# A change to a kernel

A Trainium2 kernel in Tile. Each change is traced through the code before it is run; then its result is given, and at the end why.

## The inputs

From the reference program:

~~~python
D_MODEL = 1024
BATCH = 1
SEQ = 512
DEPTH = 2
A_HEADS = 8
A_HEAD_DIM = 64
IDX_HEADS = 8
IDX_DIM = 64
TOPK_MAX = 256
B_HEADS = 8
Q_RANK = 256
KV_RANK = 128
NOPE_DIM = 64
ROPE_DIM = 32
V_DIM = 64
ROPE_THETA = 10000.0
NUM_BUCKETS = 32
MAX_DISTANCE = 128
D_FF = 2816
CONV_WIDTH = 3
Q_BLOCK = 128
LN_EPS = 1e-5
RMS_EPS = 1e-6
DEEPNORM_ALPHA = (2 * DEPTH) ** 0.25
DEEPNORM_BETA = (8 * DEPTH) ** -0.25
A_WIDTH = A_HEADS * A_HEAD_DIM
B_WIDTH = B_HEADS * V_DIM
SPLIT_SIZES = (A_WIDTH, A_WIDTH, A_WIDTH, IDX_HEADS * IDX_DIM, IDX_DIM, IDX_HEADS,
               Q_RANK, KV_RANK, ROPE_DIM, D_MODEL, D_MODEL)
IN_WIDTH = sum(SPLIT_SIZES)
CHUNK = 64
N_A_LAYERS = DEPTH // 2
N_B_LAYERS = DEPTH - N_A_LAYERS
RET_HEADS = 8
RET_QK_DIM = D_MODEL // RET_HEADS
RET_V_DIM = 2 * RET_QK_DIM
RET_QK_WIDTH = RET_HEADS * RET_QK_DIM
RET_WIDTH = RET_HEADS * RET_V_DIM
RET_IN_WIDTH = 2 * RET_QK_WIDTH + 2 * RET_WIDTH
DIFF_HEADS = 8
DIFF_V_DIM = 2 * DIFF_HEAD_DIM
EPS = 1e-6
def setup_inputs(seed=0):
    out = dict(first_inputs(seed))
    for name, value in second_inputs(seed + 1).items():
        if name != "x":
            out[name + "_2"] = value
    return out
def setup_inputs(seed=0):
    import zlib
    import numpy as np
    out = dict(_drawn_inputs(seed))
    spreads = {}
    factors = {'rel_bias': 8.0,
     'b_ada': 4.835,
     'q_norm_g': 8.0,
     'kv_norm_g': 8.0,
     'conv_b': 8.0,
     'kv_norm_2': 3.154,
     'lam_q2_2': 25.488,
     'lam_k2_2': 200.0,
     'sub_norm_b_2': 119.314,
     'lam_k1_2': 4.104}
    for name, (base, spread) in spreads.items():
        noise = np.random.default_rng([zlib.crc32(name.encode()), seed]).standard_normal(out[name].shape)
        drawn = base * np.exp(spread * noise) if base else spread * noise
        out[name] = jnp.asarray(drawn.astype(out[name].dtype))
    for name, factor in factors.items():
        out[name] = (out[name] * factor).astype(out[name].dtype)
    return out
~~~

## The kernel

This version passes the check below. Parts that the changes do not touch are left out, as marked.

~~~python
import math
from contextlib import ExitStack
import numpy as np
import concourse.bass as bass
import concourse.tile as tile
from concourse import mybir
from concourse._compat import with_exitstack
F32 = mybir.dt.float32
F32R = mybir.dt.float32r
I32 = mybir.dt.int32
BF16 = mybir.dt.bfloat16
AF = mybir.ActivationFunctionType
ALU = mybir.AluOpType
P = 128
S = 512
D = 1024
KD = D // P
NT = S // P
DEPTH = 2
HEADS = 8
D_FF = 2816
NF = D_FF // P
BUCKETS = 32
TOPK = 128
# ... lines 25 to 31 stand in the diff
_VECS = [("c", KD)]
for _l in range(DEPTH):
    _VECS += [(f"b_ada{_l}", 48), (f"ln1_g{_l}", KD), (f"ln1_b{_l}", KD), (f"ln2_g{_l}", KD), (f"ln2_b{_l}", KD),
              (f"qn{_l}", 2), (f"kvn{_l}", 1), (f"cw{_l}", 6 * NF), (f"cb{_l}", 2 * NF)]
_VECS += [("pre0", KD), ("pre1", KD), ("kvnorm", KD), ("sub", 1), ("relb", 16)]
# ... lines 37 to 46 left out
def _constants():
# ... lines 48 to 51 left out
    tri = np.zeros((P, S), f)
# ... lines 53 to 57 left out
    thr = _t5_thresholds()
# ... lines 59 to 66 left out
    dec = np.zeros((HEADS, P, S))
    e = np.arange(S)[None, :] - r[:, None]
    for h in range(HEADS):
        dec[h] = np.where(e >= 0, np.exp(np.maximum(e, 0) * gam[h]), 0.0) * (P ** -0.5)
    out["decay"] = dec.astype(f)
# ... lines 72 to 76 left out
    tabs = [np.concatenate([np.cos(anga)] * 2), np.concatenate([-np.sin(anga), np.sin(anga)]),
            np.concatenate([np.cos(angb)] * 4), np.concatenate([-np.sin(angb), np.sin(angb)] * 2)]
    out["rope2"] = np.stack(tabs).astype(f)
    return out
@with_exitstack
def kernel_body(ctx: ExitStack, tc: tile.TileContext, A: dict, out: bass.AP, upto=99, probe=None):
    nc = tc.nc
    const = ctx.enter_context(tc.tile_pool(name="const", bufs=1))
    wp = ctx.enter_context(tc.tile_pool(name="wp", bufs=RING))
    big = ctx.enter_context(tc.tile_pool(name="big", bufs=8))
    mid = ctx.enter_context(tc.tile_pool(name="mid", bufs=1))
    tiny = ctx.enter_context(tc.tile_pool(name="tiny", bufs=24))
    psum = ctx.enter_context(tc.tile_pool(name="psum", bufs=2, space=bass.MemoryType.PSUM))
    dram = ctx.enter_context(tc.tile_pool(name="dram", bufs=1, space=bass.MemoryType.DRAM))
    count = [0]
# ... lines 92 to 98 stand in the diff
        return m_t(shape, dt, "d")
    def from_dram(src, n=S, tag="d"):
        t = m_t(tag=tag)
        nc.sync.dma_start(t[:, :n], src)
# ... lines 103 to 109 stand in the diff
    banks = {"pj": 3, "lg": 2, "tr": 2, "po": 1}
    def ps_t(shape=(P, S), tag="pj"):
        return psum.tile(list(shape), F32, tag=tag, name=nm(tag), bufs=banks[tag])
    def all_banks():
        t = [ps_t(tag=tag) for tag in ("tr", "tr", "pj", "pj", "pj", "lg", "lg", "po")]
# ... lines 115 to 137 stand in the diff
    act = nc.scalar.activation
    vts = nc.vector.tensor_scalar
    vtt = nc.vector.tensor_tensor
    stt = nc.vector.scalar_tensor_tensor
    def f(ap):
        return ap.bitcast(F32)
    def split_sb(src, hi, lo):
        act(hi, src, AF.Copy)
        vtt(lo, src, f(hi), op=ALU.subtract)
    def split_new(src, tag="t"):
        n = src.shape[-1]
        hi, lo = m_t(dt=F32R, tag=tag)[:, :n], m_t(dt=F32R, tag=tag)[:, :n]
        split_sb(src, hi, lo)
        return hi, lo
    def mm3(ps, parts, start=True, stop=True):
        n = 3 * len(parts)
        i = 0
        for a, b in ((0, 2), (0, 3), (1, 2)):
# ... lines 156 to 164 stand in the diff
        return hi, lo
    def proj_T(hT, w, n=P):
        ps = ps_t()
        mm3(ps[:n], [(w[0][:, k * n:(k + 1) * n], w[1][:, k * n:(k + 1) * n], hT[0][k // 4][:, k % 4, :],
                      hT[1][k // 4][:, k % 4, :]) for k in range(KD)])
        return ps
    def proj_g(hT, src, done):
        w, ps = wload(src), ps_t()
        for n, (a, b) in enumerate(((0, 0), (0, 1), (1, 0))):
            for k in range(KD):
                nc.tensor.matmul(ps, lhsT=w[a][:, k * P:(k + 1) * P], rhs=hT[b][k // 4][:, k % 4, :],
                                 start=n == 0 and k == 0, stop=n == 2 and k == KD - 1)
            yield
        done(ps)
    def proj_first(hT, srcs, by_k=False):
        ws, pss = [wload(src) for src in srcs], [ps_t() for _ in srcs]
        for g in range(2):
            for w, ps in zip(ws, pss):
                t = slice(0, S) if by_k else slice(g * 256, (g + 1) * 256)
                ks = range(4 * g, 4 * g + 4) if by_k else range(KD)
                mm3(ps[:, t], [(w[0][:, k * P:(k + 1) * P], w[1][:, k * P:(k + 1) * P], hT[0][k // 4][:, k % 4, t],
                                hT[1][k // 4][:, k % 4, t]) for k in ks],
                    start=not by_k or g == 0, stop=not by_k or g == 1)
        return pss
    def cload(name, src, shape, dt=F32):
# ... lines 190 to 192 left out
    ident = cload("ident", A["ident"], [P, P])
    vec = cload("vec", A["vec"], [P, NV])
    small = cload("small", A["small"], [P, 4])
    tri = cload("tri", A["tri"], [P, S])
    def V(name):
        o, w = VOFF[name]
        return vec[:, o:o + w]
# ... lines 200 to 205 left out
    def rows(src, n):
        return bass.AP(tensor=src.tensor, offset=src.offset, ap=[[0, P], [1, n]])
    def rsqrt(var, eps, n, mul=1.0):
        v = s_t([P, 4])
        vts(v[:, :n], var, mul, eps, op0=ALU.mult, op1=ALU.add)
        r = s_t([P, 4])
        nc.gpsimd.tensor_tensor(r[:, :n], v[:, :n], mhalf[:, :n], op=ALU.pow)
        return r
    silu_c = const.tile([P, KD], F32, tag="silu_c", name="silu_c")
    act(silu_c, V("c"), AF.Silu)
    mod = {}
    def mod_acc(l, i, out):
        acc = [m_t(tag="acc"), m_t(tag="acc")]
        for k in range(KD):
            src = A["w_ada"][l, k * P:(k + 1) * P, i * D:(i + 1) * D]
# ... lines 221 to 237 left out
    def mod_cols(l, i):
        acc = []
        yield from mod_acc(l, i, acc)
        ps = ps_t([P, KD, 2])
        col_sums(ps, acc)
        r = const.tile([P, KD], F32, tag=f"mod{i}", name=nm("mod"))
        vtt(r, ps[:, :, 0], V(f"b_ada{l}")[:, i * KD:(i + 1) * KD], op=ALU.add)
        mod[l, i] = r
    def mod_row(l, i, scale):
        acc = []
# ... lines 248 to 260 left out
        mod[l, i] = d[0]
    def to_T(z, tt, outs):
        for q in range(2):
            ps = ps_t([P, 4, P], "tr")
            for k in range(4):
                nc.tensor.transpose(ps[:, k, :], z[q][:, k * P:(k + 1) * P], ident)
            cols = slice(tt * P, (tt + 1) * P)
            for a, b, hT in outs:
# ... lines 269 to 281 stand in the diff
    def position_tables():
        pI = m_t(dt=I32)
        nc.sync.dma_start(pI, rows(A["positions"], S))
# ... lines 285 to 287 left out
        vtt(rI, pI, pI[:, 0:1].to_broadcast([P, S]), op=ALU.subtract)
# ... lines 289 to 296 left out
        for turn, add in ((0.25, math.pi / 2), (0.0, 0.0)):
# ... lines 298 to 313 left out
    def rel_bias(rel):
# ... lines 315 to 317 left out
        vts(dl, dl, 8.0, None, op0=ALU.mult)
        dh, dr = [s_t([P, 8]).bitcast(F32R) for _ in range(2)]
        nc.vector.tensor_copy(dh, dl)
        vtt(dr, dl, f(dh), op=ALU.subtract)
        tabs = [m_t([P, 4, P], F32R) for _ in range(2)]
        zero = m_t([P, 4, P], tag="ada")
        nc.vector.memset(zero, 0.0)
        for t, d in zip(tabs, (dh, dr)):
            nc.vector.tensor_copy(t, zero)
            for g in range(4):
# ... lines 328 to 334 stand in the diff
        for s in range(S // 16):
            n = (s // 8 + 1) * P
            ps = ps_t(tag="lg")
            for g in range(4):
                m = m_t(dt=F32R, tag="pT")
                vts(m[:, :n], rel[:, :n], thr[:, s * 4 + g:s * 4 + g + 1], None, op0=ALU.is_le)
# ... lines 341 to 349 left out
    def softmax_rows(ps, mask, n, scale, l=None):
# ... lines 351 to 363 left out
    def p_to_T(p, i, pT):
        ps = ps_t([P, 4, P], "tr")
# ... lines 366 to 368 left out
        for g in range(i // 2 + 1):
            m = min(2, i + 1 - 2 * g)
            hi, lo = [t[:, :m, c] for t in pT[g]]
            src = ps[:, 2 * g:2 * g + m, :]
            act(hi, src, AF.Copy)
            vtt(lo, src, f(hi), op=ALU.subtract)
    def attend(prep, vst, mask, scale, y, tick):
        units = [(h, i) for h in range(HEADS) for i in range(NT)]
        qk, soft, pT, po, masks = {0: prep(0)}, {}, {}, {}, {}
        for n in range(-2, len(units) + 6):
# ... lines 379 to 398 left out
            if 0 <= n - 5 < len(units) and units[n - 5][1] % 2:
# ... lines 400 to 410 left out
                if g == 1:
# ... lines 412 to 415 left out
                    vtt(y[h // 2][(h % 2) * 64:(h % 2) * 64 + 64], po[h][0:64], t[0:64], op=ALU.add)
            if n >= 0:
                tick()
    def v_stack(vst, ps, tt):
        for g in range(2):
            src = ps[:, g * 256:(g + 1) * 256].rearrange("p (h d) -> p h d", h=4)
            act(vst[g][:, tt, :, 0, :], src, AF.Copy)
            vtt(vst[g][:, tt, :, 1, :], src, f(vst[g][:, tt, :, 0, :]), op=ALU.subtract)
    def new_vst():
        return [b_t([P, 4, 4, 2, 64]) for _ in range(2)]
    def mixer(l, hT, tabs):
        cosr, sinr = tabs
        if probe:
            probe("@misc", None)
        bg.tick(2)
        ps, *ps_iq = proj_first(hT, [A["w_in"][l, c] for c in (0, 4, 5)], by_k=l == 0)
        ik = m_t(dt=F32R), m_t(dt=F32R)
        for o in (0, 64):
            act(ik[0][o:o + 64], ps[0:64], AF.Copy)
            vtt(ik[1][o:o + 64], ps[0:64], f(ik[0][o:o + 64]), op=ALU.subtract)
        ms = m_t()
        act(ms[64:128], ps[64:128], AF.Copy)
        psw = ps_t([P, NT, 32], "tr")
        for tt in range(NT):
            nc.tensor.transpose(psw[:, tt, :], ms[64:96, tt * P:(tt + 1) * P], ident[64:96, 64:96])
# ... lines 441 to 443 left out
        vtt(t1[64:80], ms[64:80], cosr[64:80], op=ALU.mult)
        vtt(t2[64:80], ps[96:112], sinr[64:80], op=ALU.mult)
        vtt(t1[64:80], t1[64:80], t2[64:80], op=ALU.add)
        t3, t4 = m_t(), m_t()
        vtt(t3[96:112], ms[96:112], cosr[96:112], op=ALU.mult)
        vtt(t4[96:112], ps[64:80], sinr[96:112], op=ALU.mult)
        vtt(t3[96:112], t3[96:112], t4[96:112], op=ALU.subtract)
        nc.sync.dma_start(t1[80:96], t3[96:112])
        krt = m_t(dt=F32R)
        kr = krt[0:32], krt[32:64]
        split_sb(t1[64:96], kr[0], kr[1])
        if probe:
            probe(f"kr{l}", f(kr[0]))
        def norm_T(psl, gname, width, tick):
            raw = []
            for ps in psl:
                r = m_t()
                act(r, ps, AF.Copy)
                raw.append(r)
            n = len(raw)
            rT = []
            ss = s_t([P, 4 * n])
            for i, r in enumerate(raw):
                ps = ps_t([P, NT, P], "tr")
# ... lines 468 to 482 left out
            for i, o in enumerate(rT):
# ... lines 484 to 486 left out
                for tt in range(NT):
                    nc.tensor.transpose(ps[:, tt, :], o[:, tt, :], ident)
                g = V(gname)[:, i:i + 1]
                nf = m_t([P, NT, P])
                act(nf, ps, AF.Copy, scale=g)
                hi, lo = d_t(dt=F32R), d_t(dt=F32R)
                split_sb(nf.rearrange("p a b -> p (a b)"), hi, lo)
                res.append((hi, lo))
                tick()
            return res
        bg.tick(2)
        if probe:
            probe("@idx", None)
        sc = [None] + [m_t() for _ in range(3)]
        for j in range(4):
            bg.tick(3)
            ps = ps_iq[j] if j < 2 else proj_T(hT, wload(A["w_in"][l, 4 + j]))
            iq = m_t(dt=F32R), m_t(dt=F32R)
            act(iq[0], ps, AF.Copy)
            vtt(iq[1], ps, f(iq[0]), op=ALU.subtract)
            for h in (2 * j, 2 * j + 1):
                hr = slice((h % 2) * 64, (h % 2) * 64 + 64)
                for i in range(1, NT):
# ... lines 510 to 515 left out
                    if h == 0:
                        vts(sc[i][:, :n], r[:, :n], iw[:, i, 0:1], None, op0=ALU.mult)
                    else:
                        stt(sc[i][:, :n], r[:, :n], iw[:, i, h:h + 1], sc[i][:, :n], op0=ALU.mult, op1=ALU.add)
        sel = [tri[:, S - P:]]
        for i in range(1, NT):
            sel.append(const.tile([P, (i + 1) * P], BF16, tag=f"sel{i}", name=nm("sel")))
        def topk():
            for i in range(1, NT):
                n = (i + 1) * P
                vtt(sc[i][:, i * P:n], sc[i][:, i * P:n], tri[:, S - P:], op=ALU.add)
                if probe:
                    probe(f"sc{l}_{i}", sc[i][:, :n])
            for _ in range(TOPK // 8):
                for i in range(1, NT):
                    n = (i + 1) * P
                    m8 = s_t([P, 8])
                    nc.vector.max(m8, sc[i][:, :n])
                    nc.vector.match_replace(sc[i][:, :n], m8, sc[i][:, :n], TAKEN)
                    yield
            for i in range(1, NT):
                n = (i + 1) * P
                vts(sel[i], sc[i][:, :n], 0.1 * TAKEN, NEG, op0=ALU.is_gt, op1=ALU.mult)
        feed = Feed()
        def gate(j, a, out):
            def done(ps):
                th = m_t()
                act(th, ps, AF.Tanh, scale=0.5)
                out[j] = spill(th)
            return proj_g(hT, A["w_in"][l, 20 + 2 * j + a], done)
        ta, tb = {}, {}
        feed.add(*[gate(j, 0, ta) for j in range(KD)])
# ... lines 548 to 554 stand in the diff
            probe("@norm", None)
        w = wload(A["w_in"][l, 1])
        psk = proj_T(hT, w)
# ... lines 558 to 564 stand in the diff
        cq = norm_T(psq, f"qn{l}", 256, tick_t)
# ... lines 566 to 572 stand in the diff
            probe("@mla", None)
        yb = {}
        wv = wload(A["w_uv"][l], S)
        vst = new_vst()
        for tt in range(NT):
            ps = ps_t()
            c = slice(tt * P, (tt + 1) * P)
            mm3(ps, [(ckv[0][:, c], ckv[1][:, c], wv[0][:, :S], wv[1][:, :S])])
            v_stack(vst, ps, tt)
        wr = [wload(A["w_uqr"][l, a], S) for a in range(2)]
# ... lines 583 to 596 left out
        def prep_b(h):
# ... lines 598 to 622 left out
        def va():
            vsa.extend(new_vst())
            for g in range(2):
                pv = [ps_t([P, 2, 256]) for _ in range(2)]
                ws = [wload(A["w_in"][l, 16 + 2 * g + kk]) for kk in range(2)]
                for tt in range(NT):
                    c = slice(tt * P, (tt + 1) * P)
                    mm3(pv[tt // 2][:, tt % 2, :],
                        [(hT[0][k // 4][:, k % 4, c], hT[1][k // 4][:, k % 4, c],
                          ws[k // 4][0][:, k % 4 * 256:(k % 4 + 1) * 256],
                          ws[k // 4][1][:, k % 4 * 256:(k % 4 + 1) * 256]) for k in range(KD)])
                    yield
                for tt in range(NT):
                    src = pv[tt // 2][:, tt % 2, :].rearrange("p (h d) -> p h d", h=4)
                    act(vsa[g][:, tt, :, 0, :], src, AF.Copy)
                    vtt(vsa[g][:, tt, :, 1, :], src, f(vsa[g][:, tt, :, 0, :]), op=ALU.subtract)
        qka = {}
        def qk_a(j):
            qka[j] = []
            for a in range(2):
                def done(ps):
                    t = m_t(dt=F32R), m_t(dt=F32R)
                    act(t[0], ps, AF.Copy)
# ... lines 646 to 654 stand in the diff
            probe("@dsa", None)
        def branch(a, y, done):
            hi, lo = b_t(), b_t()
            for j in range(4):
                split_sb(y[j], hi[:, j, :], lo[:, j, :])
            for jj in range(4):
                w = wload(A["w_branch"][l, a, jj])
                for j in range(2):
                    ps = ps_t()
                    mm3(ps, [(w[0][:, (j * 4 + k) * P:(j * 4 + k + 1) * P], w[1][:, (j * 4 + k) * P:(j * 4 + k + 1) * P],
                              hi[:, k, :], lo[:, k, :]) for k in range(4)])
                    done(2 * jj + j, ps)
                    yield
        ya = {}
        mb = {}
        def done_b(j, ps):
# ... lines 671 to 677 stand in the diff
            feed.until(lambda: len(qka.get(j, [])) == 2)
            hr = slice(o * 64, o * 64 + 64)
            return [(t[0][hr], t[1][hr]) for t in qka[j]]
        def mask_a(h, i):
            n = (i + 1) * P
            b = d_t()[:, :n]
            nc.scalar.dma_start(b, bias_d[h, i * P:n, :n])
# ... lines 685 to 691 stand in the diff
        bg.flush()
        if probe:
            for j in range(4):
# ... lines 695 to 700 stand in the diff
            vtt(th, th, m, op=ALU.add)
# ... lines 702 to 734 stand in the diff
        c = const.tile([P, KD], F32, tag="aff_b", name=nm("aff_b"), bufs=2)
        stt(a, sc, 1.0, g, op0=ALU.add, op1=ALU.mult)
# ... lines 737 to 743 stand in the diff
            for n, (a, b) in enumerate(((0, 0), (0, 1), (1, 0))):
                for q in range(2):
# ... lines 746 to 755 stand in the diff
            consume(tt, pss[tt])
    def rms_scale(z, x):
        ss = s_t([P, 2])
        for q in range(2):
            act(m_t(), x[q], AF.Square, accum_out=ss[:, q:q + 1])
# ... lines 761 to 768 stand in the diff
    rel, cosr, sinr = position_tables()
    xin = []
    for g in range(2):
        t = b_t([P, 2, D], F32)
        nc.sync.dma_start(t, A["x"][g * 256:(g + 1) * 256].rearrange("(j p) c -> p j c", p=P))
        xin.append(t)
    bg.add(rel_bias(rel))
    xT = [b_t(dt=F32) for _ in range(2)]
    for tt in range(NT):
        for q in range(2):
            ps = ps_t([P, 4, P], "tr")
# ... lines 780 to 785 left out
    for q in range(2):
        acc = wp.tile([P, 2, S], F32, tag="hi", name=nm("acc"))
        for kk in range(4):
            t = b_t([P, 2, 2, S], F32)
            for j in range(2):
                k = 2 * kk + j
                src = A["w_ada"][0, k * P:(k + 1) * P, 0:2 * D].rearrange("p (s h c) -> p s h c", s=2, h=2)
# ... lines 793 to 799 left out
    for q in range(2):
# ... lines 801 to 803 left out
        ps = ps_t([P, 8, 2])
# ... lines 805 to 808 left out
        vts(t[:, 1, :], t[:, 1, :], 1.0, None, op0=ALU.add)
        ab.append(t)
    hT = new_hT()
    for q in range(2):
        for k in range(4):
            x = xT[q][:, k, :]
            if k % 2:
                act(x, x, AF.Identity, scale=ab[q][:, 1, k:k + 1], bias=ab[q][:, 0, k:k + 1])
            else:
                vts(x, x, ab[q][:, 1, k:k + 1], ab[q][:, 0, k:k + 1], op0=ALU.mult, op1=ALU.add)
            split_sb(x, hT[0][q][:, k, :], hT[1][q][:, k, :])
    if probe:
        probe("hT", f(hT[0][0][:, 0, :]))
        probe("cosr", cosr)
        probe("sinr", sinr)
# ... lines 824 to 851 stand in the diff
        if l + 1 < DEPTH:
            bg.add(mod_cols(l + 1, 0), mod_cols(l + 1, 1))
        if probe:
            probe("@up", None)
        first = proj_first(hT, [A["w_up"][l, c] for c in range(3)])
        for j in range(NF):
            uu = []
            for a_ in range(2):
                bg.tick()
                c = 2 * j + a_
                ps = first[c] if c < 3 else proj_T(hT, wload(A["w_up"][l, c]))
                u = m_t(tag="l")
                act(u, ps, AF.Identity, scale=cw[:, 3 * c + 2:3 * c + 3], bias=cb[:, c:c + 1])
                for d in (1, 2):
                    stt(u[:, d:], ps[:, :S - d], cw[:, 3 * c + 2 - d:3 * c + 3 - d], u[:, d:], op0=ALU.mult,
                        op1=ALU.add)
                uu.append(u)
            act(uu[0], uu[0], AF.Silu)
            vtt(aT[j], uu[0], uu[1], op=ALU.mult)
        if probe:
            probe(f"aT{l}", aT[0])
        bg.flush()
        g2 = mod[l, 5]
        if l + 1 < DEPTH:
            sh1, sc1 = mod[l + 1, 0], mod[l + 1, 1]
        if probe:
            probe("@down", None)
# ... lines 879 to 901 stand in the diff
        t1, t2 = m_t(tag="acc"), m_t(tag="ada")
        vtt(t1, ps, cos, op=ALU.mult)
        for o in range(0, P, 2 * half):
            vtt(t2[o:o + half], ps[o + half:o + 2 * half], sin[o:o + half], op=ALU.mult)
            vtt(t2[o + half:o + 2 * half], ps[o:o + half], sin[o + half:o + 2 * half], op=ALU.mult)
        vtt(t1, t1, t2, op=ALU.add)
        hi, lo = m_t(dt=F32R), m_t(dt=F32R)
        split_sb(t1, hi, lo)
        return hi, lo
    cos2 = [const.tile([P, S], F32, tag=f"rope{i}", name=nm("rope2")) for i in range(2)]
    for i in range(2):
# ... lines 913 to 951 stand in the diff
            mm3(o, [(sT[0][:, j, c], sT[1][:, j, c], vh[j // 2][0][:, j % 2, :], vh[j // 2][1][:, j % 2, :])
                    for j in range(i + 1)])
# ... lines 954 to 973 stand in the diff
        pB = bcast_row(post)
        def consume(tt, ps):
            ss = s_t([P, 2])
            for q in range(2):
                act(m_t(), ps[q], AF.Square, accum_out=ss[:, q:q + 1])
            tot = s_t([P, 1])
            vtt(tot, ss[:, 0:1], ss[:, 1:2], op=ALU.add)
            r = rsqrt(tot, RMS_EPS, 1, mul=1.0 / D)
            z = []
            for q in range(2):
                t, x = m_t(), from_dram(xr[tt][q])
                stt(t, ps[q], r[:, 0:1], pB[q], op0=ALU.mult, op1=ALU.mult)
                vtt(t, t, x, op=ALU.add)
                z.append(t)
            done(tt, z)
        out_proj(lhs, src, nk, consume)
# ... lines 990 to 1003 stand in the diff
    if upto <= 4:
        return
    if probe:
        probe("@diff", None)
    cos3 = [const.tile([P, S], F32, tag=f"rope{i}", name=nm("rope3")) for i in range(2)]
    for i in range(2):
        nc.sync.dma_start(cos3[i], A["rope2"][2 + i])
    blk = const.tile([P, S], F32, tag="tri", name="blk")
    nc.sync.dma_start(blk, A["blk"])
    lamb = m_t([P, 4, 64])
    nc.sync.dma_start(lamb.rearrange("p a d -> p (a d)"), rows(A["lam"], 256))
    pr = m_t([P, 2, 64])
    vtt(pr, lamb[:, 0::2, :], lamb[:, 1::2, :], op=ALU.mult)
    sm = s_t([P, 2])
# ... lines 1018 to 1024 left out
    go, ready = {}, {}
    def prep_d(h):
# ... lines 1027 to 1035 left out
        ps = ps_t([P, NT, P], "tr")
        for tt in range(NT):
# ... lines 1038 to 1044 left out
        def gate(ps):
            act(gt, ps, AF.Tanh, scale=0.5)
            stt(gt, gt, 1.0, ps, op0=ALU.add, op1=ALU.mult)
        yield from proj_g(hq, A["w_b"][h, 3], gate)
        ready[h] = k, q, v, gt
    def rows_d(h, i):
        k, q, _, _ = ready[h]
# ... lines 1052 to 1062 left out
        stt(cf, recip(s1), nlam, s0, op0=ALU.mult, op1=ALU.mult)
# ... lines 1064 to 1067 left out
        ps = ps_t([P, 2, 2, P], "po")
# ... lines 1069 to 1081 left out
        vtt(ss, ss, r0, op=ALU.mult)
        vtt(ss, ss, r0, op=ALU.mult)
        r = rsqrt(ss, RMS_EPS, NT, mul=1.0 / P)
        vtt(r, r, r0, op=ALU.mult)
        ps = ps_t([P, NT, P], "tr")
# ... lines 1087 to 1091 left out
        go[h] = spill(g)
    feed = Feed()
    feed.add(*[prep_d(h) for h in range(HEADS)])
    units = [(h, i) for h in range(HEADS) for i in range(NT)]
    soft, pT, state = {}, {}, {}
    for n in range(len(units) + 8):
# ... lines 1098 to 1103 left out
        if 0 <= n - 2 < len(units):
            h, i = units[n - 2]
            if i % 2 == 0:
                pT[h, i // 2] = new_pT(i // 2)
            p_to_T(soft.pop(n - 2), i, pT[h, i // 2])
        if 0 <= n - 4 < len(units) and units[n - 4][1] % 2:
            h, i = units[n - 4]
            values_d(h, i // 2, pT.pop((h, i // 2)))
        if 0 <= n - 5 < len(units) and units[n - 5][1] == 3:
            finish_d(units[n - 5][0])
        feed.tick(3)
    if probe:
        probe("gob0", go[0])
    def store(tt, z):
        for q in range(2):
            nc.sync.dma_start(out[tt * P:(tt + 1) * P, q * S:(q + 1) * S], z[q])
    if probe:
        probe("@outb", None)
    normed_out(lambda k: split_new(from_dram(go[k]), "pT"), lambda k: A["w_out_b"][k * P:(k + 1) * P], HEADS, A["post"][1], store)
_IN_W = [512, 512, 512, 512, 64, 8, 256, 128, 32, D, D]
def _cols(w, cols):
    w = w[:, cols]
    return np.ascontiguousarray(w.reshape(-1, P, w.shape[1]).transpose(1, 0, 2).reshape(P, -1))
def _layout(x):
    a = {}
    o = np.concatenate([[0], np.cumsum(_IN_W)])
    qa, ka, va, iq, ik, iw, cq, ckv, kr, ga, gb = [np.arange(o[i], o[i + 1]) for i in range(11)]
    misc = np.concatenate([ik, kr[:16], iw, iw, kr[16:], kr[16:]])
    tiles = [misc, ckv, cq[:P], cq[P:]] + [iq[j * P:(j + 1) * P] for j in range(4)]
# ... lines 1133 to 1158 left out
    up = []
# ... lines 1160 to 1222 left out
~~~

## The check

Each version is built for the chip and then run in the instruction-level simulator with its race detector on. The run must end, and the outputs must be finite and agree with the reference within bounds. A version can fail by a data race, a semaphore race, a deadlock, NaN or inf, wrong values, a read of memory that it has not written, or a refusal by the build. The simulator fills memory that was never written with NaN and refuses most reads of bytes that still belong to an earlier tile. Tile gives a tile its slot at its first write; tiles of one tag take their slots in the order in which the code first writes them, while other ready work may be reordered; a deadlock over slots is found when the kernel is built.

## Change 1, to the kernel above

~~~diff
--- before.py
+++ after.py
@@ -25,7 +25,9 @@
 ALPHA = (2 * DEPTH) ** 0.25
 LN_EPS = 1e-5
 RMS_EPS = 1e-6
-RAW, RING = 2, 3
+RAW, RING = 3, 4
+RET = 1.5
+TOP0, TOP1, FB, FA, HOLD = 3, 1.2, 1, 0.8, 2
 NEG = -1e30
 TAKEN = -1e38
 LAMBDA_INIT = 0.8 - 0.6 * math.exp(-0.3 * (DEPTH - 1))
@@ -92,7 +94,7 @@
     def nm(s):
         count[0] += 1
         return f"{s}_{count[0]}"
-    slots = {"t": 20, "l": 5, "pT": 10, "d": 8, "ada": 4, "acc": 2}
+    slots = {"t": 14, "l": 5, "pT": 10, "d": 8, "ada": 4, "acc": 2}
     def m_t(shape=(P, S), dt=F32, tag="t"):
         return mid.tile(list(shape), dt, tag=tag, name=nm(tag), bufs=slots[tag])
     def d_t(shape=(P, S), dt=F32):
@@ -103,7 +105,7 @@
         return t[:, :n] if n < S else t
     def spill(t):
         d = dram.tile([P, S], F32, name=nm("keep"))
-        nc.gpsimd.dma_start(d, t)
+        nc.sync.dma_start(d, t)
         return d
     def b_t(shape=(P, 4, S), dt=F32R):
         return big.tile(list(shape), dt, tag="b", name=nm("b"))
@@ -115,23 +117,26 @@
         return [t[2 * i:2 * i + 2] for i in range(NT)]
     class Feed:
         def __init__(self):
-            self.q = []
+            self.q, self.due = [], 0.0
         def add(self, *gens):
             self.q += gens
         def tick(self, n=1):
-            while n and self.q:
+            self.due += n
+            while self.due >= 1 and self.q:
                 try:
                     next(self.q[0])
-                    n -= 1
+                    self.due -= 1
                 except StopIteration:
                     self.q.pop(0)
+            if not self.q:
+                self.due = 0.0
         def until(self, done):
             while not done():
                 assert self.q
-                self.tick()
+                self.tick(1 - self.due)
         def flush(self):
             while self.q:
-                self.tick()
+                self.tick(1)
     bg = Feed()
     def s_t(shape):
         return tiny.tile(list(shape), F32, tag="s", name=nm("s"))
@@ -156,9 +161,12 @@
             for p in parts:
                 nc.tensor.matmul(ps, lhsT=p[a], rhs=p[b], start=start and i == 0, stop=stop and i == n - 1)
                 i += 1
-    def wload(src, n=1024):
+    def wload(src, n=1024, cols=None):
         raw = wp.tile([P, 1024], F32, tag="raw", name=nm("raw"), bufs=RAW)
         nc.sync.dma_start(raw[:, :n], src)
+        if cols:
+            for q in range(2):
+                vtt(raw[:, q * S:(q + 1) * S], raw[:, q * S:(q + 1) * S], cols[q], op=ALU.mult)
         hi = wp.tile([P, 1024], F32R, tag="hi", name=nm("hi"))
         lo = wp.tile([P, 1024], F32R, tag="lo", name=nm("lo"))
         split_sb(raw[:, :n], hi[:, :n], lo[:, :n])
@@ -269,13 +277,8 @@
                 hf = m_t([P, 4, P], tag="l")
                 for k in range(4):
                     c = q * 4 + k
-                    if k % 2:
-                        act(hf[:, k, :], ps[:, k, :], AF.Identity, scale=a[:, c:c + 1],
-                            bias=0.0 if b is None else b[:, c:c + 1])
-                    elif b is None:
-                        vts(hf[:, k, :], ps[:, k, :], a[:, c:c + 1], None, op0=ALU.mult)
-                    else:
-                        vts(hf[:, k, :], ps[:, k, :], a[:, c:c + 1], b[:, c:c + 1], op0=ALU.mult, op1=ALU.add)
+                    act(hf[:, k, :], ps[:, k, :], AF.Identity, scale=a[:, c:c + 1],
+                        bias=0.0 if b is None else b[:, c:c + 1])
                 split_sb(hf, hT[0][q][:, :, cols], hT[1][q][:, :, cols])
     def new_hT():
         return [b_t(), b_t()], [b_t(), b_t()]
@@ -328,7 +331,7 @@
                 for q in range(4):
                     c = g * 32 + q * 8
                     nc.vector.tensor_copy(t[q * 32:(q + 1) * 32, g, c:c + 8], f(d)[q * 32:(q + 1) * 32, :])
-        thr = const.tile([P, P], F32, tag="thr", name="thr")
+        thr = m_t([P, P], tag="ada")
         for q in range(4):
             r = slice(q * 32, (q + 1) * 32)
             vts(thr[r], rel[r, q::4], small[r, 0:1], None, op0=ALU.subtract)
@@ -548,7 +551,7 @@
         top = Feed()
         top.add(topk())
         def tick_t():
-            top.tick(6)
+            top.tick(TOP0)
             feed.tick(3)
             bg.tick(1)
         if probe:
@@ -558,7 +561,7 @@
         psq = []
         for c in (2, 3):
             bg.tick(2)
-            top.tick(3)
+            top.tick(TOP0 / 2)
             w = wload(A["w_in"][l, c])
             psq.append(proj_T(hT, w))
         ckv = norm_T([psk], f"kvn{l}", 128, tick_t)[0]
@@ -566,7 +569,7 @@
         if probe:
             probe(f"ckv{l}", f(ckv[0]))
             probe(f"cq{l}", f(cq[0][0]))
-        while feed.q or top.q:
+        while feed.q:
             tick_t()
         bg.flush()
         if probe:
@@ -646,9 +649,13 @@
                     vtt(t[1], ps, f(t[0]), op=ALU.subtract)
                     qka[j].append(t)
                 yield from proj_g(hT, A["w_in"][l, 8 + 2 * j + a], done)
-        feed.add(*[gate(j, 1, tb) for j in range(KD)], va(), qk_a(0))
-        attend(prep_b, vst, lambda h, i: (tri[:, S - (i + 1) * P:], None), 96 ** -0.5, yb, feed.tick)
+        feed.add(*[gate(j, 1, tb) for j in range(KD - HOLD)], va(), qk_a(0))
+        def tick_b():
+            feed.tick(FB)
+            top.tick(TOP1)
+        attend(prep_b, vst, lambda h, i: (tri[:, S - (i + 1) * P:], None), 96 ** -0.5, yb, tick_b)
         feed.flush()
+        top.flush()
         if probe:
             for j in range(4):
                 probe(f"yb{l}_{j}", yb[j])
@@ -671,7 +678,7 @@
             th = from_dram(tb[j], tag="t")
             stt(th, th, 1.0, ps, op0=ALU.add, op1=ALU.mult)
             mb[j] = spill(th)
-        feed.add(qk_a(1), qk_a(2), qk_a(3), branch(1, yb, done_b))
+        feed.add(qk_a(1), qk_a(2), qk_a(3), *[gate(j, 1, tb) for j in range(KD - HOLD, KD)], branch(1, yb, done_b))
         bg.add(mod_row(l, 2, 0.5), mod_cols(l, 3), mod_cols(l, 4))
         def prep_a(h):
             j, o = divmod(h, 2)
@@ -685,7 +692,7 @@
             nc.gpsimd.tensor_tensor(b[:, :n], b[:, :n], sel[i], op=ALU.add)
             return b[:, :n], b
         def tick_a():
-            feed.tick(1)
+            feed.tick(FA)
             bg.tick(1)
         attend(prep_a, vsa, mask_a, 0.125, ya, tick_a)
         feed.flush()
@@ -695,6 +702,7 @@
                 probe(f"ya{l}_{j}", ya[j])
             probe("@gate", None)
         merged = [b_t() for _ in range(4)]
+        gT = bcast_row(mod[l, 2], "t")
         def done_a(j, ps):
             th, m = from_dram(ta[j]), from_dram(mb[j])
             stt(th, th, 1.0, ps, op0=ALU.add, op1=ALU.mult)
@@ -702,33 +710,40 @@
             split_sb(th, merged[j // 4 * 2][:, j % 4, :], merged[j // 4 * 2 + 1][:, j % 4, :])
         for _ in branch(0, ya, done_a):
             pass
-        return [(merged[j // 4 * 2][:, j % 4, :], merged[j // 4 * 2 + 1][:, j % 4, :]) for j in range(KD)]
-    def bcast_row(src):
-        return [from_dram(rows(src[q * S:(q + 1) * S], S)) for q in range(2)]
-    def residual(xo, y, gB):
+        return [(merged[j // 4 * 2][:, j % 4, :], merged[j // 4 * 2 + 1][:, j % 4, :]) for j in range(KD)], gT
+    def bcast_row(src, tag="d"):
+        return [from_dram(rows(src[q * S:(q + 1) * S], S), tag=tag) for q in range(2)]
+    def residual(xo, y):
         r = []
         for q in range(2):
-            x = from_dram(xo[q])
-            t = m_t()
-            vtt(t, y[q], gB[q], op=ALU.mult)
-            stt(t, x, ALPHA, t, op0=ALU.mult, op1=ALU.add)
+            x, t = from_dram(xo[q]), m_t()
+            stt(t, x, ALPHA, y[q], op0=ALU.mult, op1=ALU.add)
             r.append(t)
         return r
-    def layer_norm(t, eps=LN_EPS):
+    def mean_rstd(x, eps=LN_EPS):
         st = s_t([P, 2, 6])
         for q in range(2):
-            nc.vector.bn_stats(st[:, q, :], t[q])
+            nc.vector.bn_stats(st[:, q, :], x[q])
         mv = s_t([P, 2])
         nc.vector.bn_aggr(mv, st)
-        r = rsqrt(mv[:, 1:2], eps, 1)
+        return mv[:, 0:1], rsqrt(mv[:, 1:2], eps, 1)[:, 0:1]
+    def layer_norm(x):
+        mu, r = mean_rstd(x)
         nm_ = s_t([P, 1])
-        stt(nm_, mv[:, 0:1], -1.0, r[:, 0:1], op0=ALU.mult, op1=ALU.mult)
+        stt(nm_, mu, -1.0, r, op0=ALU.mult, op1=ALU.mult)
+        act(x[0], x[0], AF.Identity, scale=r, bias=nm_)
+        vts(x[1], x[1], mu, r, op0=ALU.subtract, op1=ALU.mult)
+    def gain_shift(z, gB, bB, eng):
         for q in range(2):
-            act(t[q], t[q], AF.Identity, scale=r[:, 0:1], bias=nm_)
-    def gain_shift(z, gB, bB):
-        for q in range(2):
-            nc.gpsimd.tensor_tensor(z[q], z[q], gB[q], op=ALU.mult)
-            nc.gpsimd.tensor_tensor(z[q], z[q], bB[q], op=ALU.add)
+            eng.tensor_tensor(z[q], z[q], gB[q], op=ALU.mult)
+            eng.tensor_tensor(z[q], z[q], bB[q], op=ALU.add)
+    def keep_all(zs, g, b, new):
+        gB, bB = bcast_row(g), bcast_row(b)
+        for tt in range(NT):
+            gain_shift(zs[tt], gB, bB, nc.gpsimd)
+            yield
+            new[tt] = [spill(t) for t in zs[tt]]
+            yield
     def affine(l, which, sh, sc):
         g, b = V(f"{which}_g{l}"), V(f"{which}_b{l}")
         a = const.tile([P, KD], F32, tag="aff_a", name=nm("aff_a"), bufs=2)
@@ -737,7 +752,7 @@
         stt(c, sc, 1.0, b, op0=ALU.add, op1=ALU.mult)
         vtt(c, c, sh, op=ALU.add)
         return a, c
-    def out_proj(lhs, src, nk, consume, tail=3):
+    def out_proj(lhs, src, nk, consume, cols=None, tail=4):
         pss = all_banks()
         def go_(k, x, w, tt):
             c = slice(tt * P, (tt + 1) * P)
@@ -746,10 +761,10 @@
                     nc.tensor.matmul(pss[tt][q], lhsT=x[a][:, c], rhs=w[b][:, q * S:(q + 1) * S],
                                      start=k == 0 and n == 0, stop=k == nk - 1 and n == 2)
         for k in range(nk - tail):
-            w, x = wload(src(k)), lhs(k)
+            w, x = wload(src(k), cols=cols), lhs(k)
             for tt in range(NT):
                 go_(k, x, w, tt)
-        ops = [(k, lhs(k), wload(src(k))) for k in range(nk - tail, nk)]
+        ops = [(k, lhs(k), wload(src(k), cols=cols)) for k in range(nk - tail, nk)]
         for tt in range(NT):
             for k, x, w in ops:
                 go_(k, x, w, tt)
@@ -761,8 +776,8 @@
         tot = s_t([P, 1])
         vtt(tot, ss[:, 0:1], ss[:, 1:2], op=ALU.add)
         r = rsqrt(tot, RMS_EPS, 1, mul=1.0 / D)
-        for q in range(2):
-            vts(z[q], x[q], r[:, 0:1], None, op0=ALU.mult)
+        act(z[0], x[0], AF.Copy, scale=r[:, 0:1])
+        vts(z[1], x[1], r[:, 0:1], None, op0=ALU.mult)
     xr = [[A["x"][tt * P:(tt + 1) * P, q * S:(q + 1) * S] for q in range(2)] for tt in range(NT)]
     if probe:
         probe("@mod0", None)
@@ -824,28 +839,25 @@
     if upto <= 0:
         return
     for l in range(DEPTH):
-        merged = mixer(l, hT, (cosr, sinr))
+        merged, gT = mixer(l, hT, (cosr, sinr))
         if probe:
             probe(f"merged{l}", f(merged[0][0]))
         if upto <= 1:
             return
         if probe:
             probe("@wout", None)
-        g1, sh2, sc2 = mod[l, 2], mod[l, 3], mod[l, 4]
+        sh2, sc2 = mod[l, 3], mod[l, 4]
         a, b = affine(l, "ln1", sh2, sc2)
-        gT, gB, bB = bcast_row(g1), bcast_row(A["ln_rows"][l, 0]), bcast_row(A["ln_rows"][l, 1])
-        new = [None] * NT
+        new, zs = [None] * NT, []
         hT = new_hT()
         def mixed(tt, ps):
-            z = residual(xr[tt], ps, gT)
+            z = residual(xr[tt], ps)
             layer_norm(z)
             to_T(z, tt, [(a, b, hT)])
-            gain_shift(z, gB, bB)
-            new[tt] = [spill(t) for t in z]
-        out_proj(lambda k: merged[k], lambda k: A["w_out"][l, k * P:(k + 1) * P], KD, mixed)
+            zs.append(z)
+        out_proj(lambda k: merged[k], lambda k: A["w_out"][l, k * P:(k + 1) * P], KD, mixed, cols=gT)
         xr = new
-        if probe:
-            probe(f"x1_{l}", xr[0][0])
+        bg.add(keep_all(zs, A["ln_rows"][l, 0], A["ln_rows"][l, 1], new))
         aT = [t[:, k, :] for t in [b_t(dt=F32) for _ in range(4)] for k in range(4)] + [m_t() for _ in range(NF - 16)]
         cw, cb = V(f"cw{l}"), V(f"cb{l}")
         bg.add(mod_row(l, 5, 1.0))
@@ -879,23 +891,32 @@
         last = l + 1 == DEPTH
         if not last:
             a, b = affine(l, "ln2", sh1, sc1)
-        gT, gB, bB = bcast_row(g2), bcast_row(A["ln_rows"][l, 2]), bcast_row(A["ln_rows"][l, 3])
-        new = [None] * NT
+        gT = bcast_row(g2)
+        if last:
+            gB, bB = bcast_row(A["ln_rows"][l, 2], "t"), bcast_row(A["ln_rows"][l, 3], "t")
+        new, zs = [None] * NT, []
         hT = new_hT()
         def fed(tt, ps):
-            z = residual(xr[tt], ps, gT)
-            layer_norm(z)
+            z = residual(xr[tt], ps)
             if not last:
+                layer_norm(z)
                 to_T(z, tt, [(a, b, hT)])
-            gain_shift(z, gB, bB)
-            new[tt] = [spill(t) for t in z]
-            if last:
-                rms_scale(z, z)
-                to_T(z, tt, [(V("pre0"), None, hT)])
-        out_proj(lambda k: split_new(aT[k], "pT"), lambda k: A["w_down"][l, k * P:(k + 1) * P], NF, fed)
+                zs.append(z)
+            else:
+                mu, r = mean_rstd(z)
+                y = [m_t(), m_t()]
+                for q, e in ((1, nc.gpsimd), (0, nc.vector)):
+                    e.scalar_tensor_tensor(z[q], z[q], mu, gB[q], op0=ALU.subtract, op1=ALU.mult)
+                for q, e in ((1, nc.gpsimd), (0, nc.vector)):
+                    e.scalar_tensor_tensor(z[q], z[q], r, bB[q], op0=ALU.mult, op1=ALU.add)
+                rms_scale(y, z)
+                to_T(y, tt, [(V("pre0"), None, hT)])
+                new[tt] = [spill(t) for t in z]
+        out_proj(lambda k: split_new(aT[k], "pT"), lambda k: A["w_down"][l, k * P:(k + 1) * P], NF, fed,
+                 cols=gT)
         xr = new
-        if probe:
-            probe(f"x2_{l}", xr[0][0])
+        if not last:
+            bg.add(keep_all(zs, A["ln_rows"][l, 2], A["ln_rows"][l, 3], new))
         if upto <= 2 + l:
             return
     def rope_split(ps, cos, sin, half):
@@ -913,39 +934,48 @@
         nc.sync.dma_start(cos2[i], A["rope2"][i])
     if probe:
         probe("@ret", None)
-    goT = []
-    for h in range(HEADS):
-        pqk = proj_first(hT, [A["w_in_a"][h, a] for a in range(2)])
-        qk = [rope_split(ps, cos2[0], cos2[1], 64) for ps in pqk]
-        vh = [(m_t([P, 2, 256], F32R), m_t([P, 2, 256], F32R)) for _ in range(2)]
+    goT, ready = [], {}
+    def prep_r(h):
+        qk = []
+        def done(ps):
+            qk.append(rope_split(ps, cos2[0], cos2[1], 64))
+        if h == 0:
+            for ps in proj_first(hT, [A["w_in_a"][h, a] for a in range(2)]):
+                done(ps)
+        else:
+            for a in range(2):
+                yield from proj_g(hT, A["w_in_a"][h, a], done)
+        vh = [(m_t([P, 2, 256], F32R, "pT"), m_t([P, 2, 256], F32R, "pT")) for _ in range(2)]
         sg = [m_t([P, 2, 256]) for _ in range(2)]
         for which in range(2):
             pv = [ps_t([P, 2, 256]) for _ in range(2)]
             ws = [wload(A["w_in_a"][h, 2 + 2 * which + kk]) for kk in range(2)]
             for tt in range(NT):
                 c = slice(tt * P, (tt + 1) * P)
-                for kk in range(2):
-                    mm3(pv[tt // 2][:, tt % 2, :],
-                        [(hT[0][kk][:, k, c], hT[1][kk][:, k, c], ws[kk][0][:, k * 256:(k + 1) * 256],
-                          ws[kk][1][:, k * 256:(k + 1) * 256]) for k in range(4)], start=kk == 0, stop=kk == 1)
-            for g in range(2):
-                if which == 0:
-                    act(vh[g][0], pv[g], AF.Copy)
-                    vtt(vh[g][1], pv[g], f(vh[g][0]), op=ALU.subtract)
-                else:
-                    act(sg[g], pv[g], AF.Silu)
-        dec = from_dram(A["decay"][h])
-        sT = b_t(), b_t()
+                mm3(pv[tt // 2][:, tt % 2, :],
+                    [(hT[0][k // 4][:, k % 4, c], hT[1][k // 4][:, k % 4, c],
+                      ws[k // 4][0][:, k % 4 * 256:(k % 4 + 1) * 256],
+                      ws[k // 4][1][:, k % 4 * 256:(k % 4 + 1) * 256]) for k in range(KD)])
+                if tt % 2:
+                    g = tt // 2
+                    if which == 0:
+                        act(vh[g][0], pv[g], AF.Copy)
+                        vtt(vh[g][1], pv[g], f(vh[g][0]), op=ALU.subtract)
+                    else:
+                        act(sg[g], pv[g], AF.Silu)
+                yield
+        ready[h] = qk, vh, sg
+    def scores_r(qk, dec, sT):
         for j in range(NT):
             n = S - j * P
             ps = ps_t(tag="lg")
             c = slice(j * P, (j + 1) * P)
             mm3(ps[:, :n], [(qk[1][0][:, c], qk[1][1][:, c], qk[0][0][:, j * P:], qk[0][1][:, j * P:])])
-            t = m_t()
+            t = m_t(tag="l")
             vtt(t[:, :n], ps[:, :n], dec[:, :n], op=ALU.mult)
             split_sb(t[:, :n], sT[0][:, j, j * P:], sT[1][:, j, j * P:])
-        po = [ps_t([P, 2, 256], t) for t in ("po", "lg")]
-        mv = s_t([P, NT, 2])
+            yield
+    def values_r(sT, vh, po, mv):
         for i in range(NT):
             c = slice(i * P, (i + 1) * P)
             o = po[i // 2][:, i % 2, :]
@@ -954,20 +984,43 @@
             st = s_t([P, 6])
             nc.vector.bn_stats(st, o)
             nc.vector.bn_aggr(mv[:, i, :], st)
+            yield
+    def finish_r(po, mv, sg):
         r = rsqrt(mv[:, :, 1], RMS_EPS, 4)
-        pst = [ps_t(tag="tr"), ps_t(tag="tr")]
+        ts = []
         for g in range(2):
             t = m_t([P, 2, 256])
             for i in (2 * g, 2 * g + 1):
                 vts(t[:, i % 2, :], po[g][:, i % 2, :], mv[:, i, 0:1], r[:, i:i + 1], op0=ALU.subtract, op1=ALU.mult)
             vtt(t, t, sg[g], op=ALU.mult)
+            ts.append(t)
+        yield
+        yield
+        pst = [ps_t(tag="tr"), ps_t(tag="tr")]
+        for g in range(2):
             for i in (2 * g, 2 * g + 1):
                 for e in range(2):
-                    nc.tensor.transpose(pst[e][:, i * P:(i + 1) * P], t[:, i % 2, e * P:(e + 1) * P], ident)
+                    nc.tensor.transpose(pst[e][:, i * P:(i + 1) * P], ts[g][:, i % 2, e * P:(e + 1) * P], ident)
         for e in range(2):
-            t = m_t()
+            t = m_t(tag="l")
             act(t, pst[e], AF.Copy)
             goT.append(spill(t))
+    feed, tail = Feed(), Feed()
+    feed.add(*[prep_r(h) for h in range(HEADS)])
+    for h in range(HEADS):
+        feed.until(lambda: h in ready)
+        qk, vh, sg = ready.pop(h)
+        dec = from_dram(A["decay"][h])
+        sT = b_t(), b_t()
+        for _ in scores_r(qk, dec, sT):
+            feed.tick(RET)
+            tail.tick(1)
+        tail.flush()
+        po, mv = [ps_t([P, 2, 256], t) for t in ("po", "lg")], s_t([P, NT, 2])
+        for _ in values_r(sT, vh, po, mv):
+            feed.tick(RET)
+        tail.add(finish_r(po, mv, sg))
+    tail.flush()
     if probe:
         probe("go0", goT[0])
     def normed_out(lhs, src, nk, post, done):
@@ -990,14 +1043,17 @@
     if probe:
         probe("@outa", None)
     hk, hq = new_hT(), new_hT()
-    new = [None] * NT
+    new, ys = [None] * NT, []
     def between(tt, z):
-        new[tt] = [spill(t) for t in z]
         y = [m_t(), m_t()]
         rms_scale(y, z)
-        to_T(y, tt, [(V("kvnorm"), None, hk), (V("pre1"), None, hq)])
+        to_T(y, tt, [(V("kvnorm"), None, hk)])
+        new[tt] = [spill(t) for t in z]
+        ys.append(y)
     normed_out(lambda k: split_new(from_dram(goT[k]), "pT"), lambda k: A["w_out_a"][k * P:(k + 1) * P], 16,
                A["post"][0], between)
+    for tt in range(NT):
+        to_T(ys[tt], tt, [(V("pre1"), None, hq)])
     xr = new
     if probe:
         probe("x3", xr[0][0])
~~~

### Trace

1. Hunks in order:
- `RAW, RING = 3, 4`, pacing constants. Tags raw, hi, lo.
- t slots 20 to 14. `spill` moves to `nc.sync`.
- `Feed` counts in fractions with `due`.
- `wload` gains `cols`, multiplied into raw.
- `to_T` puts all four scalings on ScalarE.
- `thr` moves from const to tag ada.
- top-k is paced into `attend` of branch b. Two gates are held back for branch a.
- `gT` is loaded in the mixer with tag t. The gate goes into weight columns.
- `residual`, `mean_rstd`, `layer_norm`, `gain_shift` are reworked. `keep_all` is deferred to `bg`.
- `out_proj` tail 3 to 4. `rms_scale` is split over two engines.
- The last `fed` uses `scalar_tensor_tensor` on two engines.
- Retention becomes generators `prep_r`, `scores_r`, `values_r`, `finish_r`, with vh in pT and score temporaries in l.
- `between` keeps y in `ys`; hq is filled later.

2. Space. raw, hi and lo each gain one 4096-byte slot: +12288 bytes per partition. Tag t loses six 2048-byte slots: -12288. `thr` leaves const, -512, and fits an existing 2048-byte ada slot. The net is -512 bytes, so it fits where the old one fit.

3. Can `Feed` stall? With due = 0.8, `tick(1 - self.due)` brings due to 1 and `next` runs. If rounding leaves it just below 1, `until` calls again with the tiny rest, and it reaches 1. StopIteration subtracts nothing but pops, so the loop moves to the next generator. `flush` adds 1 each time. No endless loop.

4. Gate in the weights. `raw[:, q*S:(q+1)*S]` times `cols[q]` scales output column q*512+c by g, equal to the old `y[q]*gB[q]`. Who writes gT first? `bg.flush()` finishes `mod_row(l, 2, 0.5)` before `bcast_row(mod[l, 2], "t")`. For w_down, the flush precedes `g2`. `bcast_row` is defined in the body before any call of `mixer`. Closed.

5. `out_proj` tail 4. ops holds 4 hi and 4 lo, exactly RING. `split_new(..., "pT")` holds 8 of 10. k = 0 slots are released by `go_(0)` before k = 4 is written. raw needs one at a time. Every use of gT precedes the first `consume`.

6. t slots around `keep_all`. In `mixed`, z for four row tiles takes 8 slots. In the up loop, aT[16..21] takes 6 more when written, at j = 16 on: 8+6 = 14, already the limit. Is z still live then? `keep_all` is first in the queue, has 8 yields, and the loop ticks twice per j, so all z are spilled near j = 4. The FFN temporaries are tag l. Closed before j = 16.

7. Layer 1 mixer. `bg.tick(2)` retires z of tile 0, leaving 6. ik 2, ms, t1, t2, t3, t4 give 13; krt makes 14, and t2, t4, ms have had their last reads. The next tick(2) retires tile 1. The ticks of 3 at j = 0, 1 end the generator. Its four d tiles go before `norm_T` takes its six. xr is read only in `mixed`, when the list has been filled. Generator arguments are bound at creation, so rebinding `new` is harmless.

8. Top-k. 16 rounds × 3 = 48 yields. About eight `tick_t` calls give 24, the two half ticks 3, leaving about 21; at 1.2 per unit they end near unit 18 of 32. `top.flush()` stands before `mask_a` reads sel, so sel is written before its first read. sc[1..3] now stays in t in branch b. The temporaries of `prep_b` and the allocation of y stand in omitted lines, so the exact t peak with 14 slots cannot be formed. The printed tiles alone, sc 3 and krt 1, leave ten. The same limit applies in branch a, where qka pairs overlap.

9. Held gates. tb[6], tb[7] precede `branch(1, yb, done_b)` in the feed, so `done_b` finds them. They read hT, 4 b slots; with vsa 2 and branch hi/lo 2 that is 8, as vst is finished. merged is written after the feed is flushed, when hT is dead.

10. Last `fed`. gB and bB take 4 t; with aT's 6 that is 10. Then z 2, y 2 and scratch 1 beside the 4 give 9. (z-mu)*g, then times r plus b, is the old LayerNorm. All GpSimd operands are in SBUF, PSUM having been left in `residual`. Whether GpSimd takes a scalar-tensor-tensor form the Trainium skill does not say; it only forbids PSUM there, and nothing printed rejects it.

11. Retention slots. At head h: qk 4, sg 2, old sg 2, ts 2 = 10, next head's first pair 2 more = 12. After `finish_r`, the second pair gives 4+4+2 = 10. vh of two heads is 8 of 10 pT. sT of two heads plus hT is 8 b.

12. Retention PSUM. The previous head's po holds the po bank and one lg bank. Score block j = 0 uses the other lg bank, then `tail.tick(1)` reads po in the first part of `finish_r`, freeing both. So j = 1 and later have room, and `tail.flush()` precedes the new po. pj: two pv and one next projection, 3. Could interleaving break accumulation, since the PSUM page says a start clears the whole bank's bits? Each `mm3` on a half bank ends before its yield, so no two groups are open in one bank.

13. sT is read only at blocks j ≤ i, columns i*128 on, within `j*P:` as written. goT is appended in head order, since tail is a queue.

14. `between`: at tile 3, ys 6, y 2, z 2, scratch 1 = 11 of 14. hk and hq are 8 b with hT dead. hq is completed before the next stage.

15. `spill` on sync is a plain F32 copy, SBUF to DRAM. The DMA page ties cast and accumulate to GpSimd, not a plain copy. DRAM tile dependencies are tracked, so reads wait. `thr` stays in its ada slot while `rel_bias` runs; zero takes another, of four.

16. Forecast: no printed line gives a fault. The riskiest new access is z kept in t beside aT, closed by `bg.add(keep_all(...))` placed first and two ticks per j. What remains is the unseen t peak in attention with 14 slots, and the GpSimd form. A pass is the likelier result.

Verdict before the run: it passes the check (chance of passing: 75 in 100).

### Result

The version was refused by the build.

~~~text
ValueError: I-16101: Engine Pool is invalid for TensorScalarPtr instruction. Must be DVE. A scalar_tensor_tensor runs only on the Vector engine (DVE), and the compiler refuses the program. Use nc.vector.scalar_tensor_tensor
  line 1276, in kernel: kernel_body(tc, aps, out)
  line 915, in kernel_body: out_proj(lambda k: split_new(aT[k], "pT"), lambda k: A["w_down"][l, k * P:(k + 1) * P], NF, fed,
  line 771, in out_proj: consume(tt, pss[tt])
  line 909, in fed: e.scalar_tensor_tensor(z[q], z[q], mu, gB[q], op0=ALU.subtract, op1=ALU.mult)
~~~

## Trying a fix

The build refuses a TensorScalarPtr instruction on Pool: `scalar_tensor_tensor` runs only on DVE. Line 909 is the first such call in `fed`, reached from `out_proj` at line 915 through `consume` at line 771; line 1276 only calls `kernel_body`. The change put `nc.gpsimd` into `for q, e in ((1, nc.gpsimd), (0, nc.vector))`, and q = 1 comes first, so the first call in the last layer already fails. The second loop has the same slip with `r` and `bB[q]`. A repair can issue all four calls on the Vector engine; the existing `stt` does so and keeps the fused arithmetic, the order and the tiles. Pool forms of `tensor_tensor` would need more instructions or broadcast operands. The other printed Pool compute calls, in `rsqrt`, `mask_a` and `gain_shift`, are `tensor_tensor`.

~~~diff
--- before.py
+++ after.py
@@ -906,8 +906,8 @@
                 mu, r = mean_rstd(z)
                 y = [m_t(), m_t()]
-                for q, e in ((1, nc.gpsimd), (0, nc.vector)):
-                    e.scalar_tensor_tensor(z[q], z[q], mu, gB[q], op0=ALU.subtract, op1=ALU.mult)
-                for q, e in ((1, nc.gpsimd), (0, nc.vector)):
-                    e.scalar_tensor_tensor(z[q], z[q], r, bB[q], op0=ALU.mult, op1=ALU.add)
+                for q in (1, 0):
+                    stt(z[q], z[q], mu, gB[q], op0=ALU.subtract, op1=ALU.mult)
+                for q in (1, 0):
+                    stt(z[q], z[q], r, bB[q], op0=ALU.mult, op1=ALU.add)
                 rms_scale(y, z)
                 to_T(y, tt, [(V("pre0"), None, hT)])
~~~

All four calls now use the engine that the message demands, with the same operands and values, so this refusal goes. No tile or byte is added. The refusal came while the last `fed` was traced, so the retention code after it and the slot scheduling have not been tested. Tag t with 14 slots instead of 20 in the attention branches is the main remaining risk, since some of its tiles stand in left-out lines. A pass is somewhat likelier than a hidden deadlock. Chance of passing: 68 in 100.

The patched version passed the check.

The run confirms the cause and, for the simulator, the slot scheduling and retention code behind the refusal; the patched version was not run on a chip. The patch cures the fault for the check and keeps the arithmetic. It gives up the Pool share of this LayerNorm. That share could stay with `z[1]` normalized by `vts`, as `layer_norm` does with `x[1]`, then scaled and shifted by `nc.gpsimd.tensor_tensor`, as in `gain_shift`. That form was not run.

## Why change 1 failed

The rule comes from the build's message: a `scalar_tensor_tensor` runs only on the Vector engine, whatever memory its operands lie in. Before the change these lines were protected because the last layer used `layer_norm` and `gain_shift`, whose Pool calls were plain `tensor_tensor`, and every printed `scalar_tensor_tensor` call went through `stt`, bound to `nc.vector`.

On a chip. The build refuses this version, so no program exists and nothing reaches a chip.

The trace in hindsight. Step 10 went wrong. It reached the right line and asked the right question, then closed on "nothing printed rejects it". The absence of a rule was taken as permission.

The printed code gave a warning. Before the change every printed `scalar_tensor_tensor` goes through `stt = nc.vector.scalar_tensor_tensor`, while the printed GpSimd compute calls are all `tensor_tensor`. The two loops in `fed` are the first printed place that sends the fused form to another engine. That does not prove a refusal, but it marks a pairing of engine and instruction that no passing line covers.

Step 16 named it as a remaining risk, yet called the storage of `z` the riskiest new access. Its forecast that no printed line gives a fault was false.

Step 8 also counted short. The printed `qk_a(0)` runs in the feed of branch b and writes four more tiles of tag t, and `gate` writes `th` there, so the printed tiles leave fewer than ten slots. The other open point, the peak of tag t in attention, did no harm: the patched version keeps the 14 slots and passed.

To carry over. When a change moves a fused instruction such as `scalar_tensor_tensor` to another engine, by an engine variable in a loop or otherwise, check that this engine accepts that very instruction. Legal memory operands and a passing `tensor_tensor` there do not show it.
